# A change to a kernel

A Trainium2 kernel in raw Bass. Each change is traced through the code before it is run; then its result is given, and at the end why.

## The inputs

From the reference program:

~~~python
D_MODEL = 1024
BATCH = 1
SEQ = 1024
DEPTH = 1
GLA_HEADS = 4
GLA_KEY_DIM = D_MODEL // 2
GLA_VALUE_DIM = D_MODEL
GLA_HEAD_K = GLA_KEY_DIM // GLA_HEADS
GLA_HEAD_V = GLA_VALUE_DIM // GLA_HEADS
GATE_RANK = 16
GATE_NORMALIZER = 16.0
CHUNK = 64
POOL_GROUPS = 4
POOL_WIDTH = D_MODEL // 2
POOL_GROUP_W = POOL_WIDTH // POOL_GROUPS
POOL_OUT_GROUP_W = D_MODEL // POOL_GROUPS
POOL_WINDOWS = (2, 4, 8, 16)
N_BRANCHES = 2
D_FF = -(-8 * D_MODEL // (3 * 256)) * 256
IN_WIDTH = 2 * GLA_KEY_DIM + 2 * GLA_VALUE_DIM + 2 * GATE_RANK + POOL_WIDTH + N_BRANCHES * D_MODEL
EPS = 1e-6
ML_HEADS = 4
ML_QK = 64
ML_V = 128
ML_CONV = 4
ML_CHUNK = 64
MLA_HEADS = 8
MLA_NOPE = 64
MLA_ROPE = 32
MLA_V = 64
MLA_Q_RANK = 256
MLA_KV_RANK = 128
ROPE_THETA = 10000.0
Q_BLOCK = 128
D_FF_2 = 4 * D_MODEL
ML_WIDTH = ML_HEADS * ML_V
MLA_WIDTH = MLA_HEADS * MLA_V
MIX_WIDTH = ML_WIDTH + MLA_WIDTH
QK_COLS = 2 * ML_HEADS * ML_QK
GATE_COLS = 2 * ML_HEADS
_drawn_inputs = setup_inputs
def setup_inputs(seed=0):
    out = dict(first_inputs(seed))
    for name, value in second_inputs(seed + 1).items():
        if name != "x":
            out[name + "_2"] = value
    return out
def setup_inputs(seed=0):
    import zlib
    import numpy as np
    out = dict(_drawn_inputs(seed))
    spreads = {}
    factors = {'b_decay_fwd': 3.6,
     'b_decay_bwd': 3.493,
     'conv_b_2': 23.009,
     'q_norm_2': 6.955,
     'kv_norm_2': 4.3,
     'ml_head_norm_2': 8.0}
    for name, (base, spread) in spreads.items():
        noise = np.random.default_rng([zlib.crc32(name.encode()), seed]).standard_normal(out[name].shape)
        drawn = base * np.exp(spread * noise) if base else spread * noise
        out[name] = jnp.asarray(drawn.astype(out[name].dtype))
    for name, factor in factors.items():
        out[name] = (out[name] * factor).astype(out[name].dtype)
    return out
~~~

## The kernel

This version passes the check below. Parts that the changes do not touch are left out, as marked.

~~~python
import itertools
from contextlib import ExitStack
import concourse.bass as bass
from concourse import mybir
ALU = mybir.AluOpType
ACT = mybir.ActivationFunctionType
AX = mybir.AxisListType
F32 = mybir.dt.float32
F32R = mybir.dt.float32r
I32 = mybir.dt.int32
BF16 = mybir.dt.bfloat16
P = 128
# ... lines 13 to 42 left out
NORMS = [("mix", 8), ("ffn", 8), ("final", 8), ("mix2", 0), ("post_mix", 8),
# ... lines 44 to 90 left out
    order = (0, 3, 4, 1, 2, 5, 6)
# ... lines 92 to 115 left out
class Step:
    def __init__(self, c, s=0, i=0):
        self.c, self.s, self.i = c, s, i
    def __add__(self, k):
        return Step(self.c + k, self.s, self.i)
    def times(self, m, plus=0):
        v = self.c * m + plus
        return self.i * (self.s * m) + v if self.s else v
    @property
    def par(self):
        return self.c % 2
    def nth(self, plus=0):
        v = self.c // 2 + 1 + plus
        return self.i * (self.s // 2) + v if self.s else v
    def landed(self):
        return self.i * (8 * self.s) + LANDED[self.c] if self.s else LANDED[self.c]
# ... lines 132 to 144 left out
PAIRED = ("x_loaded o_back gab_loaded  r_stored stored unit_out w_landed x_back x1_spilled").split()
# ... lines 146 to 164 left out
def two_block_kernel(nc, A, out):
# ... lines 166 to 180 left out
    proj = dram("proj", (N_IN * P, T))
# ... lines 182 to 191 left out
    with ctx:
        def sb(name, shape, dt=F32, c=ctx):
            return c.enter_context(nc.sbuf_tensor(name, shape, dt))
        S = {n: ctx.enter_context(nc.semaphore(n)) for n in SEMS}
# ... lines 196 to 321 left out
        def load_unit(sp, u, src, nk=KT, parts=None):
# ... lines 323 to 374 left out
        def mm_unit(pe, u, xhi, xlo, nk=KT, wait_k=None, pair=None, to=None, ks=None, w=None, begin=True, end=True,
                    halves=(0, 1), back=-1):
            pe.wait_ge(S["w_split"], u.times(1, 1))
            if pair is not None:
# ... lines 379 to 381 left out
            out = PS[u.par if pair is None else pair] if to is None else to
# ... lines 383 to 401 left out
        def norm_add(dve, name, k, src=None):
            m = SQ_BASE[name] + k
            sq = stage[:, m % 2, :] if src is None else src
# ... lines 405 to 445 left out
        def spread_at(pe, name, k0=3):
            return lambda k: norm_spread(pe, name) if k == k0 else None
# ... lines 448 to 453 left out
        OPERAND = {"mix": 0, "mix2": 8}
        def norm_act(act, name, ready, g=None, hi=None, src=acc, nk=KT, dst=rstd):
            for k in range(nk):
                ready(act, k)
                if hi is not None:
# ... lines 459 to 461 left out
        def norm_dve(dve, name, ready, g=None, hi=None, lo=None, src=acc, nk=KT):
            for k in range(nk):
                if hi is not None:
# ... lines 465 to 467 left out
        def lo_wait(pe, name):
            return lambda k: pe.wait_ge(S["lo_ready"], OPERAND[name] + k + 1)
        def no_wait(eng, k):
            pass
        def stores_before(u, first, before):
            f = first if first % 2 == u.par else first + 1
            return u.nth(-(f // 2 + 1) + before[u.par])
        def store_dve(dve, u, first, before, pair=None):
            dve.wait_ge(S["unit_done"], u.times(1, 1))
            if not (u.s == 0 and stores_before(u, first, before) == 0):
                v = stores_before(u, first, before)
                dve.wait_ge(S["stored"][u.par], v * 16)
            dve.tensor_tensor(stage[:, u.par, :], PS[u.par if pair is None else pair][:, :], rstd[:, :],
                              ALU.mult).then_inc(S["unit_out"][u.par], 1)
        def store_act(act, u, dst):
            act.wait_ge(S["unit_out"][u.par], u.nth())
            act.dma_start(dst, stage[:, u.par, :]).then_inc(S["stored"][u.par], 16)
        ALL_IN = (16 * ((N_IN + 1) // 2), 16 * (N_IN // 2))
        B2 = ((N_IN + 1) // 2, N_IN // 2)
        N0_IN2 = sum((U_IN2 + j) % 2 == 0 for j in range(N_IN2))
        ALL_IN2 = (ALL_IN[0] + 16 * N0_IN2, ALL_IN[1] + 16 * (N_IN2 - N0_IN2))
        def all_stored(eng, counts):
            for i in range(2):
                eng.wait_ge(S["stored"][i], counts[i])
        N_CONST = 7
        def start_pool(pool):
            pool.memset(ident[:, :], 0.0).then_inc(S["consts_ready"], 1)
            pool.memset(ones[:, :], 1.0).then_inc(S["consts_ready"], 1)
            pool.memset(maskb[:, :], 1.0).then_inc(S["consts_ready"], 1)
            pool.memset(negm[:, :], 0.0).then_inc(S["consts_ready"], 1)
            pool.wait_ge(S["consts_ready"], 4)
            pool.affine_select(out=ident[:, :], in_=ident[:, :], compare_op=ALU.not_equal, fill=1.0, base=0,
                               pattern=[[-1, P]], channel_multiplier=1).then_inc(S["consts_ready"], 1)
            pool.affine_select(out=maskb[:, :], in_=maskb[:, :], compare_op=ALU.is_gt, fill=0.0, base=0,
                               pattern=[[-1, P]], channel_multiplier=1).then_inc(S["consts_ready"], 1)
            pool.affine_select(out=negm[:, :], in_=negm[:, :], compare_op=ALU.is_ge, fill=-BIG, base=0,
                               pattern=[[-1, P]], channel_multiplier=1).then_inc(S["consts_ready"], 1)
        def start_sp(sp):
            def load_x(h):
                sp.dma_start(xin[:, 4 * h:4 * h + 4, :],
                             x_in[4 * h * P:(4 * h + 4) * P, :].rearrange("(c p) d -> p c d", p=P))\
                  .then_inc(S["x_loaded"][h], 16)
            load_x(0)
            for name, n in VEC_ROWS:
                v = A[name][0] if len(A[name].shape) > 1 else A[name]
                if len(v.shape) == 2:
                    v = v.rearrange("a n -> (a n)")
                sp.dma_start(vrow[VEC[name]:VEC[name] + n, :], v.rearrange("(k p) -> k p", p=P))\
                  .then_inc(S["vec_loaded"], 16)
            load_x(1)
        def start_pe(pe):
            pe.wait_ge(S["consts_ready"], N_CONST)
            for h in range(2):
                if h == 1:
                    pe.wait_ge(S["vec_loaded"], 16 * len(VEC_ROWS))
                    pe.transpose(PS[2][:, 0:NVEC], vrow[0:NVEC, :], ident[0:NVEC, 0:NVEC]).then_inc(S["vec_t"], 1)
                pe.wait_ge(S["x_loaded"][h], 16)
                for k in range(KT):
                    n = h * KT + k
                    if n >= 4:
                        pe.wait_ge(S["xt_ev"], n - 3)
                    bank = PS[n % 4 // 2][:, n % 2 * HALF:n % 2 * HALF + HALF]
                    for c in range(4):
                        tr = pe.transpose(bank[:, c * P:(c + 1) * P],
                                          xin[:, 4 * h + c, k * P:(k + 1) * P], ident[:, :])
                    tr.then_inc(S["xt_tr"], 1)
        def start_act(act):
            for h in range(2):
                if h == 1:
                    act.wait_ge(S["vec_t"], 1)
                    act.activation(cols[:, :], PS[2][:, 0:NVEC], ACT.Copy).then_inc(S["cols_ready"], 1)
                for k in range(KT):
                    n = h * KT + k
                    act.wait_ge(S["xt_tr"], n + 1)
                    act.activation(acc[:, k, h * HALF:(h + 1) * HALF],
                                   PS[n % 4 // 2][:, n % 2 * HALF:n % 2 * HALF + HALF], ACT.Copy)\
                       .then_inc(S["xt_ev"], 1)
            act.wait_ge(S["xt_ev"], 2 * KT)
            act.dma_start(tile_of(x_d, 0, KT), acc[:, :, :]).then_inc(S["x_spilled"], 16)
            act.wait_ge(S["cols_ready"], 1)
# ... lines 548 to 559 stand in the diff
            in_steps(sp, do)
        def in_pool(pool):
            in_steps(pool, lambda e, u, c0, j, r0=None: split_unit(e, u))
        def in_pe(pe):
# ... lines 564 to 570 stand in the diff
        def in_act(act):
            def do(e, u, c0, j, r0=None):
                store_act(e, u, proj[bass.ds(r0, P), :] if j is None else proj[j * P:(j + 1) * P, :])
            in_steps(act, do)
        def in_dve(dve):
            dve.wait_ge(S["rstd_ready"], NORM_AT["mix"] + 1)
            in_steps(dve, lambda e, u, c0, j, r0=None: store_dve(e, u, 0, (0, 0)))
        NORM16 = 1.0 / 16.0
        QSCALE = float(P) ** -0.5
        MID, END = (63, 64), (P - 1, 0)
        Ering = [lt[:, :], mn[:, :]]
        MID0 = 25
        MIDS = (N_IN - MID0) // GH
        def order(d):
            return list(range(C)) if d == 0 else list(range(C - 1, -1, -1))
        def mid_bank(i):
            return 1 if i == 1 else 0
        def mid_weights(sp, u):
            c0 = REST0 + (u - MID0) * P
            if u < N_IN:
                load_unit(sp, Step(u), w_in[:, :, c0:c0 + P])
# ... lines 592 to 602 stand in the diff
                    sp.wait_ge(S["qk_weighted"], 8 * h)
                sp.dma_start(gq, proj[h * P:(h + 1) * P, :]).then_inc(S["qk_loaded"], 16)
                sp.dma_start(gk, proj[(4 + h) * P:(5 + h) * P, :]).then_inc(S["qk_loaded"], 16)
                if h:
                    sp.wait_ge(S["vt_ready"], 2 * h)
                sp.dma_start(gv, tile_of(proj, 8 + 2 * h, 2)).then_inc(S["v_loaded"], 16)
            def gate(h):
# ... lines 610 to 617 stand in the diff
                    if h == GH - 1 and i == MIDS - 1:
                        sp.wait_ge(S["o_lo"], 1)
                        sp.dma_start(ub, proj[25 * P:26 * P, :]).then_inc(S["u_loaded"], 16)
                    sp.wait_ge(S["unit_out"][u.par], u.nth())
                    sp.dma_start(proj[u.c * P:(u.c + 1) * P, :], stage[:, u.par, :])\
                      .then_inc(S["stored"][u.par], 16)
                    mid_weights(sp, u.c + 2)
                    if i == 2 and h < GH - 1:
                        qkv(h + 1)
                    if i == 2 and h == GH - 1:
                        sp.wait_ge(S["qk_weighted"], 8 * GH)
                        sp.wait_ge(S["vt_ready"], 2 * GH)
                        sp.wait_ge(S["o_stored"], 32 * (GH - 1))
                        for k in range(6):
                            sp.dma_start(oback[k], o_d[k * P:(k + 1) * P, :]).then_inc(S["o_back"][k // 5], 16)
                if h < GH - 1:
                    gate(h + 1)
        def mid_pool(pool):
            for u in range(MID0, N_IN):
                split_unit(pool, Step(u))
        def wup_pool(pool):
            pool.memset(wup[:, :, :], 0.0).then_inc(S["wup_zero"], 1)
        def wup_sp(sp):
            sp.wait_ge(S["wup_zero"], 1)
            sp.dma_start(wup[0:16, 0, :], A["w_decay_up_fwd"][0]).then_inc(S["gla_loaded"], 16)
            sp.dma_start(wup[16:32, 1, :], A["w_decay_up_bwd"][0]).then_inc(S["gla_loaded"], 16)
        def gla_pe(pe):
            pe.wait_ge(S["gla_loaded"], 48)
            pe.wait_ge(S["unit_out"][1], MID0 // 2)
            def z(h, d):
                if d == 0 and h:
                    pe.wait_ge(S["state_step"], 14 * h)
                if d == 1:
                    pe.wait_ge(S["sc_fwd"], h + 1)
                for b in range(2):
                    mm = pe.matmul(PS[3 - 2 * d][:, b * HALF:(b + 1) * HALF], wup[:, d, h * P:(h + 1) * P],
                                   lrT[:, b * HALF:(b + 1) * HALF], start=True, stop=True)
                mm.then_inc(S["z_ready"], 1)
            def turn_v(h):
                pe.wait_ge(S["v_loaded"], 16 * (h + 1))
                if h:
                    pe.wait_ge(S["o_gate"], 4 * h - 1)
                for half in range(2):
                    if half:
                        pe.wait_ge(S["z_min"], 2 * h + 1)
                        pe.wait_ge(S["z_log"], 6 * h + 1)
                        if h:
                            pe.wait_ge(S["o_rstd"], h)
                    for c in range(4):
                        for e in range(2):
                            tr = pe.transpose(PS[2 + half][:, c * 256 + e * P:c * 256 + (e + 1) * P],
                                              gv[:, e, (4 * half + c) * P:(4 * half + c + 1) * P], ident[:, :])
                    tr.then_inc(S["vt_ready"], 1)
            def scores(h, d):
                n = 2 * h + d
                pe.wait_ge(S["qk_weighted"], 4 * n + 3)
                if d == 0 and h:
                    pe.wait_ge(S["o_gate"], 4 * h - 3)
                if d == 1:
                    u = Step(MID0 + MIDS * h + 1)
                    pe.wait_ge(S["unit_out"][u.par], u.nth())
                for c in range(C):
                    mm = pe.matmul(PS[1][:, c * P:(c + 1) * P], ks[:, c * P:(c + 1) * P],
                                   qs[:, c * P:(c + 1) * P], start=True, stop=True)
                mm.then_inc(S["sc_ready"], 1)
            def turn_k(h, d):
                n = 2 * h + d
                pe.wait_ge(S["qk_weighted"], 4 * n + 4)
                pe.wait_ge(S["vtok_ready"], 2 * h + 2)
                if n:
                    pe.wait_ge(S["state_step"], 7 * n)
                for c in range(C):
                    tr = pe.transpose(PS[2][:, c * P:(c + 1) * P], kd[:, c * P:(c + 1) * P], ident[:, :])
                tr.then_inc(S["kdt_ready"], 1)
            def keys_values(h, d):
                pe.wait_ge(S["kdtok_ready"], 2 * h + d + 1)
                for i, c in enumerate(order(d)[:C - 1]):
                    mm = pe.matmul(PS[3 - i // 4][:, i % 4 * 256:(i % 4 + 1) * 256], kdtok[:, c, :],
                                   vtok[:, c, :], start=True, stop=True)
                    if i == 3:
# ... lines 698 to 723 left out
            def mid_unit(h, i, amid=None):
                u = Step(MID0 + MIDS * h + i)
# ... lines 726 to 831 left out
        def gla_dve(dve):
# ... lines 833 to 839 left out
            def evacuate(h, i):
                store_dve(dve, Step(MID0 + MIDS * h + i), 0, (0, 0), pair=mid_bank(i))
# ... lines 842 to 1129 left out
        def x1_spilled(eng, k):
            eng.wait_ge(S["x1_spilled"][k % 2], 16 * (k // 2 + 1))
# ... lines 1132 to 1378 left out
        def mix1_dve(dve, i, steps):
            dve.wait_ge(S["h_times"], 3 * (i + 1))
            dve.wait_ge(*count("s_post", posted(2 * i + 1, "11")))
            mix(dve, i, 4 * i, steps)
# ... lines 1383 to 1461 left out
        def fin_ready(eng, n):
            eng.wait_ge(*count("s_post", posted(P1_LAST - 3 + n // 2, "21" if n == 6 else "12")))
# ... lines 1464 to 1554 left out
        def in2_sp(sp):
            for j, t in enumerate(IN2_ORDER):
# ... lines 1557 to 1571 left out
                if j == 8:
                    for i in range(3, 5):
                        sp.wait_ge(S["stored"][(U_IN2 + i) % 2], stored2(i))
                    sp.dma_start(lat[:, :, :], tile_of(proj2, 13, 3)).then_inc(S["lat_loaded"], 16)
                    sp.dma_start(KR, proj2[16 * P + 64:17 * P, :]).then_inc(S["lat_loaded"], 16)
                if j == 12:
                    for i in range(7, 9):
                        sp.wait_ge(S["stored"][(U_IN2 + i) % 2], stored2(i))
# ... lines 1580 to 1736 left out
        def gates_sp(sp):
            sp.wait_ge(S["x_spilled"], 32)
            sp.wait_ge(S["stored"][U_IN2 % 2], stored2(0))
# ... lines 1740 to 2390 left out
        def wo2_act(act):
            def tile(n):
# ... lines 2393 to 2397 left out
                if t is None:
# ... lines 2399 to 2592 left out
        def pair_weights(sp, p):
# ... lines 2594 to 2600 left out
            for i, c0 in enumerate(cols_):
                sp.dma_start(raw_of(p)[:, i, :, :], w[:, k0:k0 + 2 * n, c0:c0 + P])\
# ... lines 2603 to 2660 left out
        def weight_lo(eng, m):
# ... lines 2662 to 2665 left out
            eng.wait_ge(*count("sw_hi", parted(m)))
            if m and low_on_dve(m) != low_on_dve(m - 1):
                eng.wait_ge(*count("sw_lo", parted(m - 1)))
            eng.tensor_tensor(wslo[ring(m)][:, 0:n], weight_block(p, r), wshi[ring(m)][:, 0:n].bitcast(F32),
# ... lines 2670 to 2852 left out
        def mix(dve, h, n0, steps):
# ... lines 2854 to 2966 left out
        def mix2_dve(dve, q, steps):
            dve.wait_ge(*count2("h_square", 4 * q + 4))
            mix(dve, q, BEFORE2["h_mixed"] + 4 * q, steps)
# ... lines 2970 to 3276 left out
        def _(act):
            start_act(act)
            norm_act(act, "mix", no_wait, "norm_mix", h1hi)
# ... lines 3280 to 3306 left out
        def _(dve):
            norm_dve(dve, "mix", no_wait, "norm_mix", h1hi, h1lo)
# ... lines 3309 to 3350 left out
~~~

## The check

Each version is built for the chip and then run in the instruction-level simulator with its race detector on. The run must end, and the outputs must be finite and agree with the reference within bounds. A version can fail by a data race, a semaphore race, a deadlock, NaN or inf, wrong values, a read of memory that it has not written, or a refusal by the build. The simulator fills memory that was never written with NaN and refuses most reads of bytes that still belong to an earlier tile.

## Change 1, to the kernel above

~~~diff
--- before.py
+++ after.py
@@ -548,12 +548,12 @@
         LR0 = 3072
         REST0 = LR0 + 32
         def in_steps(eng, do):
-            for j in range(2):
-                do(eng, Step(j), j * P, j)
+            do(eng, Step(0), 0, 0)
+            do(eng, Step(1), LR0, 24)
             with eng.Fori(0, 11) as i:
                 for j in range(2):
-                    do(eng, Step(2 + j, 2, i), i * (2 * P) + (2 + j) * P, None, i * (2 * P) + (2 + j) * P)
-            do(eng, Step(24), LR0, 24)
+                    do(eng, Step(2 + j, 2, i), i * (2 * P) + (1 + j) * P, None, i * (2 * P) + (1 + j) * P)
+            do(eng, Step(24), 23 * P, 23)
         def in_sp(sp):
             def do(e, u, c0, j, r0=None):
                 load_unit(e, u, w_in[:, :, bass.ds(c0, P)] if j is None else w_in[:, :, c0:c0 + P])
@@ -564,7 +564,7 @@
             def do(e, u, c0, j, r0=None):
                 first = j == 0
                 mm_unit(e, u, h1hi, h1lo, wait_k=lo_wait(e, "mix") if first else
-                        spread_at(e, "mix") if j == 1 else None)
+                        spread_at(e, "mix") if j == 24 else None)
                 if first:
                     norm_sum(e, "mix", KT)
             in_steps(pe, do)
@@ -592,11 +592,8 @@
             else:
                 ya_wo_unit(sp, u - N_IN)
         def gla_sp(sp):
-            for u in (MID0, MID0 + 1):
-                mid_weights(sp, u)
             sp.wait_ge(S["x_spilled"], 16)
-            for i in range(2):
-                sp.wait_ge(S["stored"][i], 16 * ((MID0 + 1 - i) // 2))
+            sp.wait_ge(S["stored"][1], 16)
             sp.dma_start(lrT, proj[24 * P:24 * P + 32, :]).then_inc(S["gla_loaded"], 16)
             def qkv(h):
                 if h:
@@ -610,8 +607,14 @@
                 if h:
                     sp.wait_ge(S["o_gate"], 4 * h)
                 sp.dma_start(gr, tile_of(proj, 16 + 2 * h, 2)).then_inc(S["r_loaded"], 16)
+            for i in range(2):
+                sp.wait_ge(S["stored"][i], 16 * (10 - i))
             qkv(0)
             gate(0)
+            for u in (MID0, MID0 + 1):
+                mid_weights(sp, u)
+            for i in range(2):
+                sp.wait_ge(S["stored"][i], 16 * ((MID0 + 1 - i) // 2))
             for h in range(GH):
                 for i in range(MIDS):
                     u = Step(MID0 + MIDS * h + i)
~~~

### Trace

1. Hunks in diff order.
- Hunk 1, `in_steps`: the pairing of unit and column tile changes. Unit 1 takes `LR0` (row tile 24), the loop takes tiles from 1, and unit 24 takes tile 23. It touches `w_in` columns, `proj` rows and `j`.
- Hunk 2, `in_pe`: the `spread_at` test changes from `j == 1` to `j == 24`.
- Hunk 3, `gla_sp`: the two `mid_weights` calls leave the top. The wait before `lrT` becomes `stored[1]` >= 16.
- Hunk 4, `gla_sp`: waits `16 * (10 - i)` stand before `qkv(0)` and `gate(0)`. After them come `mid_weights` and the old full `stored` waits.

2. Is every tile still made exactly once?
Unit 0 gives columns 0..127 to tile 0. Unit 1 gives columns 3072..3199 to rows 24*P..25*P.
The loop at i=0 has units 2 and 3 with c0 = 128 and 256, tiles 1 and 2. At i=5, units 12 and 13 have c0 = 1408 and 1536, tiles 11 and 12. At i=10, units 22 and 23 have c0 = 2688 and 2816, tiles 21 and 22.
Unit 24 has `23 * P` = 2944..3071, tile 23. So tiles 0..24 each appear once, with column start equal to row start except for tile 24, which keeps `LR0` as before.
`IN_WIDTH` is 5664, so 3200 is in bounds. Every source is still P columns wide, so the load shape per unit is the same and the unit-indexed counts `times`, `nth` and `landed` see the same steps 0..24.

3. Does each callback get the right argument?
`do(eng, Step(1), LR0, 24)` passes j = 24, so `in_sp` takes the static slice and `in_act` stores to `proj[24*P:25*P]`. In `in_pe`, `first = j == 0` holds for unit 0 only. `j == 24` holds for unit 1 only, because unit 24 now passes 23 and the loop passes None.
The norm spread therefore stays at unit 1. This matters because `in_dve` opens with `rstd_ready`; had it moved to unit 24, no unit could have been evacuated. The changed test closes that.

4. Can `stored[1]` >= 16 be met without unit 1's store?
For unit 1, `stores_before(u, 0, (0,0))` uses f = 1 and gives nth(-1) = 0, so no wait. Unit 3 is `Step(3, 2, 0)`: nth(-1) = 3//2 + 1 - 1 = 1, so DVE waits for `stored[1]` >= 16 before writing `stage[:, 1, :]`. `store_act` for unit 3 waits on `unit_out[1]` >= 2.
Unit 3's store therefore cannot be in flight before unit 1's full count of 16, and the value 16 belongs to one DMA. The skill's DMA page warns that two DMAs in flight on one semaphore break such a wait; this stage gate keeps one per parity in flight. The `lrT` read of rows 24*P..24*P+32 follows their writer.

5. Are tiles for head 0 stored when read?
Tile t in 1..22 is made by unit t+1. `qkv(0)` reads tiles 0, 4, 8, 9, which are units 0, 5, 9, 10. `gate(0)` reads 16 and 17, units 17 and 18.
Unit 18 is the tenth even unit (0,2,..,18), needing `stored[0]` >= 160; the wait gives 16*10 = 160. Unit 17 is the ninth odd unit (1,3,..,17), needing 144; the wait gives 16*9 = 144. Both are exact.
The gate of step 4 holds for later units: unit 20 is (i=9, c=2), nth(-1) = 9 + 2 - 1 = 10, so its stage write waits for `stored[0]` >= 160. Unit 19 is (i=8, c=3), nth(-1) = 8 + 2 - 1 = 9, wait 144. No later store can contribute early.

6. Later heads: `qkv(1)` is issued at h=0, i=2, behind the retained waits `16 * ((MID0 + 1 - i) // 2)`, i.e. 208 and 192. These cover all 13 even and 12 odd units up to 24. The last gate, tiles 22 and 23 for h=3, needs units 23 and 24 and is also behind them. `proj` reads are covered.

7. Do the early loads overwrite bytes still in use?
The placement of `lrT`, `gq`, `gk`, `gv` and `gr` stands in left-out lines. The retained `x_spilled` wait suggests they may lie over `acc`, so `acc` is traced.
Its readers are the spill DMA (`x_spilled` >= 16) and the norm code that makes `h1hi` and `h1lo` and the squares. Unit 0 on PE waits by `lo_wait` for every k, and `norm_sum` follows it. Unit 1 is evacuated only after `rstd_ready`. `stored[1]` >= 16 comes after unit 1's evacuation by DVE, hence after the norm code's reads; the spill DMA is covered by the `x_spilled` wait.
`h1hi`, `h1lo`, the weight buffers and `stage` cannot have been the old destination safely, since units 25 onward still use them beside the head data in the passing version. Nothing printed shows an overlap with something live only through unit 24.

8. Do consumers start too early now that the loaded semaphores rise sooner?
`gla_pe` waits `gla_loaded` >= 48 and `unit_out[1]` >= 12, i.e. unit 23 evacuated. It stands behind unit 24's matmuls. The first `z` uses PS[3] and `turn_v(0)` uses PS[2] and PS[3]; the input units use PS[u.par], banks of PS[0] and PS[1]. `scores(0,0)` writes PS[1], last used by unit 23, whose evacuation is already waited for. Unit 24's PS[0] is read by DVE ahead of its own GLA work.
For unit 25, `store_dve` itself waits `stored[1]` >= 192 before overwriting its stage slot. SP's mixed store counts follow the retained full waits, so act's unit 24 store is complete before SP adds to `stored`.

9. Can the delayed `mid_weights` stall anything?
SP has issued loads through unit 24 in `in_sp` before it reaches `gla_sp`. `stored[0]` = 160 and `stored[1]` = 144 need only units up to 18. For h=0, both `qkv` and `gate` skip their `if h:` waits. `mid_weights` for 25 and 26 then comes before the full `stored` wait, as before, and units up to 24 need neither. The load order 24, 25, 26 is preserved, so weight-buffer counts do not shift. With the loads through unit 24 already issued, waiting for these stores cannot form a cycle.

10. Other operands: the dynamic offsets are the same kind of expression with 1+j for 2+j. No new buffer appears and no operand changes engine.

11. Weighing: mapping, callbacks, counts and progress all agree. The riskiest access is the early load of `gr` from tiles 16 and 17 while units 19..24 are still running; `sp.wait_ge(S["stored"][i], 16 * (10 - i))` closes it exactly. The residual doubt is the hidden placement of the `g*` buffers. The forecast is that the version should pass.

Verdict before the run: it passes the check (chance of passing: 87 in 100).

### Result

The version passed the check.

## Why change 1 passed

A near version failed with a data race:

~~~text
RaceCondition: Single-core race (core 0)
READ(proj) without proper synchronization with prior op WRITE(proj) that updates stored0 to 160, but this READ only waited on stored0 >= 144. Both are SDMA packets (numbered per (queue, engine) ring, over the whole run, in the order their producers registered them): prior is packets on HWDGE queue of Activation (qActDynamicHW) engines 0,1,2,3,4,5,6,7,8,9,10,11,12,13,14,15 (#19 on engine 0); current is packets on HWDGE queue of SP (qSPDynamicHW) engines 0,1,2,3,4,5,6,7,8,9,10,11,12,13,14,15 (#49 on engine 0): different DMA queues, and nothing but a waited semaphore orders packets across queues. [cut]
[cut]
~~~

From that version to this one:

~~~diff
--- before.py
+++ after.py
@@ -565,5 +565,5 @@
                 first = j == 0
                 mm_unit(e, u, h1hi, h1lo, wait_k=lo_wait(e, "mix") if first else
-                        spread_at(e, "mix") if c0 is LR0 else None)
+                        spread_at(e, "mix") if j == 24 else None)
                 if first:
                     norm_sum(e, "mix", KT)
@@ -609,9 +609,11 @@
                 sp.dma_start(gr, tile_of(proj, 16 + 2 * h, 2)).then_inc(S["r_loaded"], 16)
             for i in range(2):
-                sp.wait_ge(S["stored"][i], 16 * 9)
+                sp.wait_ge(S["stored"][i], 16 * (10 - i))
             qkv(0)
             gate(0)
             for u in (MID0, MID0 + 1):
                 mid_weights(sp, u)
+            for i in range(2):
+                sp.wait_ge(S["stored"][i], 16 * ((MID0 + 1 - i) // 2))
             for h in range(GH):
                 for i in range(MIDS):
~~~

The change makes SP read `proj` for head 0 while units 19 to 24 may still be running, so everything rests on exact store counts. After the reorder unit t+1 makes tile t for t = 1..22. `gate(0)` reads tiles 16 and 17, made by units 17 and 18. Unit 18 is the tenth even unit (0, 2, .., 18), so `stored[0]` must reach 160. Unit 17 is the ninth odd one, so `stored[1]` must reach 144. The line `sp.wait_ge(S["stored"][i], 16 * (10 - i))` gives exactly these. `store_dve` waits for the previous same-parity store before it refills a stage slot, so no later store can supply part of a count.

The near version had `16 * 9` for both. Its message names a write that updates `stored0` to 160 and a read that waited only for 144. That write is unit 18's store of tile 17. The read is most likely `gr`, the only head 0 load that covers tile 17. The rule comes from the message and the skill's DMA page: across queues only a waited completion count orders a read after a write. The near version also lacked the later waits for 208 and 192, which cover tiles 22 and 23; no message shown reports a fault there. Its `c0 is LR0` test picks the same unit as `j == 24`, so that edit is inert here.

On a chip. No chip run of this version is shown, and a pass in the simulator leaves that open.

The trace in hindsight. The forecast was right. Step 5 decided it: it mapped tiles 16 and 17 to units 17 and 18, counted ten even and nine odd stores, and closed the read with 160 and 144; 160 is the very count the near version missed. Step 4's one-store-per-parity argument and step 6's 208 and 192 also recount correctly. One detail of step 2 is false: tile 24 is no exception, since `LR0` = 3072 = 24 * 128, so its column start equals its row start too; the conclusion stands. Step 7 rested on left-out lines: where `lrT`, `gq`, `gk`, `gv` and `gr` lie was inferred from the `x_spilled` wait. Step 8's claim that the GLA work stands behind unit 24's matmuls, and step 9's SP order, also lean on unprinted code. The pass settles those doubts for the simulator only.

To carry over. When production order is permuted and a consumer's wait is cut from "all stored" to a prefix, map each tile read to its new unit and count the stores separately for each parity semaphore. Check too that a full wait still precedes the later reads, and that no later store can supply part of the shortened count.
